# A change to a kernel

A Trainium2 kernel in raw Bass. Each change is traced through the code before it is run; then its result is given, and at the end why.

## The inputs

From the reference program:

~~~python
D_MODEL = 1024
BATCH = 1
SEQ = 256
DEPTH = 2
CHUNK = 64
N_MIXERS = 2
N_LAYERS_A = (DEPTH + 1) // 2
N_LAYERS_B = DEPTH // 2
SGU_BLOCK = 128
SGU_WIDTH = 2 * D_MODEL
SGU_GROUPS = 16
SGU_GROUP_DIM = SGU_WIDTH // SGU_GROUPS
RWKV_HEAD_DIM = 64
RWKV_HEADS = D_MODEL // RWKV_HEAD_DIM
DECAY_LORA = 64
AAA_LORA = 64
MV_LORA = 32
GATE_LORA = 128
FFN_HIDDEN = 4 * D_MODEL
RMS_EPS = 1e-6
LN_EPS = 1e-5
GN_EPS = 64e-5
DEPTH_2 = 1
ATTN_HEADS = 8
HEAD_DIM = 64
ATTN_WIDTH = ATTN_HEADS * HEAD_DIM
Q_BLOCK = 128
POOL_WINDOWS = (2, 4, 8, 16)
POOL_GROUPS = len(POOL_WINDOWS)
POOL_WIDTH = D_MODEL - ATTN_WIDTH
POOL_GROUP_DIM = POOL_WIDTH // POOL_GROUPS
IN_WIDTH = 3 * ATTN_WIDTH + ATTN_HEADS + POOL_WIDTH
N_EXPERT_GROUPS = 4
EXPERTS_PER_GROUP = 8
TOP_K_EXPERT = 2
D_EXPERT = 256
N_MOD = 6
EPS = 1e-6
NEG_INF = -1e30
FGATE_BIAS_INIT = 3.0
_drawn_inputs = setup_inputs
def setup_inputs(seed=0):
    out = dict(first_inputs(seed))
    for name, value in second_inputs(seed + 1).items():
        if name != "x":
            out[name + "_2"] = value
    return out
def setup_inputs(seed=0):
    import zlib
    import numpy as np
    out = dict(_drawn_inputs(seed))
    spreads = {}
    factors = {'sgu_b_in': 4.034,
     'sgu_ln_g': 3.485,
     'sgu_ln_b': 6.029,
     'rwkv_w_lora_a': 8.0,
     'rwkv_w_lora_b': 8.0,
     'rwkv_a0': 3.892,
     'rwkv_k_k': 4.035,
     'rwkv_k_a': 3.482,
     'rwkv_ln_g': 4.721,
     'rwkv_ln_b': 7.67,
     'norm_mix_g_2': 8.0,
     'norm_ffn_g_2': 4.723,
     'norm_final_g_2': 8.534,
     'b_fgate_2': 37.508,
     'pool_scale_2': 2.828,
     'b_router_group_2': 8.0,
     'b_router_expert_2': 8.0}
    for name, (base, spread) in spreads.items():
        noise = np.random.default_rng([zlib.crc32(name.encode()), seed]).standard_normal(out[name].shape)
        drawn = base * np.exp(spread * noise) if base else spread * noise
        out[name] = __import__('jax').numpy.asarray(drawn.astype(out[name].dtype))
    for name, factor in factors.items():
        out[name] = (out[name] * factor).astype(out[name].dtype)
    return out
~~~

## The kernel

This version passes the check below. Parts that the changes do not touch are left out, as marked.

~~~python
from contextlib import ExitStack
import numpy as np
import concourse.bass as bass
from concourse import mybir
F32 = mybir.dt.float32
F32R = mybir.dt.float32r
ALU = mybir.AluOpType
ACT = mybir.ActivationFunctionType
AX = mybir.AxisListType
P = 128
SEQ, D = 256, 1024
TT = SEQ // P
KT = D // P
SGU = 2 * D
SG = SGU // P
FFN = 4 * D
HEADS, HD = 16, 64
CH = 64
NCH = SEQ // CH
AH = 8
# ... lines 21 to 27 stand in the diff
NMOD = 6
CAP = 32
FOUR = 4
OCT = 8 * CAP
EXTRA = 16
# ... lines 33 to 35 left out
RING = 4
AHEAD = 3
SLOT = 2048
STAGES = [("sgu_v", 8), ("sgu_u", 8), ("sgu_out", 8), ("ffn0", 32), ("rwkv_k", 4), ("rwkv_r", 4),
          ("rwkv_v", 4), ("rwkv_o", 4), ("ffn1", 32), ("in2", 8), ("out2", 4)]
FIRST, PIECES = {}, 0
for _name, _count in STAGES:
    FIRST[_name] = PIECES
# ... lines 44 to 78 left out
    half = np.arange(P)[:, None] // HD
# ... lines 80 to 85 left out
def pool_matrices():
    out = np.zeros((PG, SEQ, SEQ), np.float32)
    for g, w in enumerate(WINDOWS):
        for t in range(SEQ):
            lo = max(0, t - w + 1)
# ... lines 91 to 99 left out
    rows = np.zeros((P, 2 + AH // 2))
# ... lines 101 to 116 left out
def build(nc, a, out):
    with ExitStack() as ctx:
        sems = {}
        def sem(name):
            if name not in sems:
                sems[name] = ctx.enter_context(nc.semaphore(name))
            return sems[name]
# ... lines 124 to 130 left out
        raw = [sb(f"raw{i}", SLOT) for i in range(RING)]
        whi = [sb(f"whi{i}", SLOT, F32R) for i in range(RING)]
        wlo = [sb(f"wlo{i}", SLOT, F32R) for i in range(RING)]
        X = sb("X", TT * D)
# ... lines 135 to 145 left out
        Xv = X[:, :].rearrange("p (t d) -> p t d", t=TT)
        def slot(i, n=1):
            return arena[:, i * SLOT:(i + n) * SLOT]
        def slot_r(name, i, cols, skip=0):
            return sb(name, cols, F32R, at=arena_at + 4 * (i * SLOT + skip))
        def tiles(ap, k=KT):
            return ap.rearrange("p (k t) -> p k t", k=k)
        def cc(name, lo=0, n=None):
            n = CST_WIDTH[name] if n is None else n
            return cst[:, CST[name] + lo:CST[name] + lo + n]
# ... lines 156 to 160 left out
        ss = small[:, 0:2]
        std = small[:, 6:8]
        eps = small[:, 60:61]
# ... lines 164 to 225 left out
        cum = s_c[:, 3 * P:3 * P + TT * SEQ].rearrange("p (t n) -> p t n", t=TT)
        f_cols = s_c[:, 3 * P + TT * SEQ:]
        cact = scr[:, 8:16]
# ... lines 229 to 234 stand in the diff
        x_normal = tiles(slot(9), TT)
        rstd_first = scr[:, 80:82]
        ss_first, std_first, eps_first = scr[:, 82:84], scr[:, 84:86], scr[:, 86:88]
        qT, kT = tiles(slot(5)[:, 0:1024], 4), tiles(slot(5)[:, 1024:2048], 4)
        vtm, utm = tiles(slot(6)[:, 0:1024], TT), tiles(slot(6)[:, 1024:2048], TT)
        poolm = slot(7).rearrange("p (t g n) -> p t g n", t=TT, g=PG)
        f_at = 11 * SLOT
# ... lines 242 to 283 left out
        Yh, Yl = slot_r("Yh", 0, D), slot_r("Yl", 0, D, D)
        XhT, XlT = tiles(Hh[:, :], TT), tiles(Hl[:, :], TT)
        def by_rows(t):
            return Xv[:, t, :].rearrange("p (j k) -> p k j", k=KT)
        C2h, C2l = slot_r("C2h", 8, SLOT), slot_r("C2l", 9, SLOT)
        C2hT, C2lT = tiles(C2h[:, :]), tiles(C2l[:, :])
        ro = arena[:, 11 * SLOT:11 * SLOT + D]
        ps = ctx.enter_context(nc.psum_tensor("ps", [P, 8, 512], F32))
        x_part, acc_done = sem("x_part"), sem("acc_done")
# ... lines 293 to 298 stand in the diff
        hi_done, lo_done, used = sem("hi_done"), sem("lo_done"), sem("pieces_done")
# ... lines 300 to 318 stand in the diff
        def krows(w):
            return w.rearrange("(k p) n -> p k n", p=P)
        ffn_w1 = [krows(a["ffn_w1"][i]) for i in range(2)]
        ffn_w2 = [krows(a["ffn_w2"][i]) for i in range(2)]
# ... lines 323 to 325 left out
        def _(sp):
            def load(n, src, i=None, k=KT, per=0):
                if i is not None:
                    sp.wait_ge(lo_done, i * per + (n - RING + 1))
                elif n >= RING:
                    sp.wait_ge(*low_of(n - RING))
                sp.dma_start(piece(raw, n, k), src).then_inc(raw_in[n % RING], 16)
            sp.dma_start(Xv[:, 0, :], a["x"][0][0:P, :]).then_inc(sem("x_in0"), 16)
            sp.dma_start(ident, a["consts"][:, CST["ident"]:CST["ident"] + P]).then_inc(sem("ident_in"), 16)
            sp.dma_start(Xv[:, 1, :], a["x"][0][P:SEQ, :]).then_inc(sem("x_in1"), 16)
            sp.dma_start(col[:, :], a["cols"]).then_inc(sem("col_in"), 16)
# ... lines 337 to 346 left out
            with sp.Fori(0, ROUNDS) as i:
                for j in range(2):
                    load(n + j, ffn_w1[0][:, :, bass.ds(i * 512 + 256 * j, 256)], i, per=4)
                for j in range(2):
                    load(n + 2 + j, ffn_w2[0][:, bass.ds(i * 4 + 2 * j, 2), :], i, k=2, per=4)
            def ffn1_load(r, j):
                sp.wait_ge(*(low_of_round(r - 1, j) if r else low_of(FFN1 + j - RING)))
                src = (ffn_w1[1][:, :, 512 * r + 256 * j:512 * r + 256 * (j + 1)] if j < 2 else
# ... lines 355 to 364 stand in the diff
                for c in range(4):
                    if name == "rwkv_v":
                        load(FIRST[name] + c, w[:, 4 * (c % 2):4 * (c % 2) + 4, 512 * (c // 2):512 * (c // 2 + 1)], k=4)
                    else:
                        load(FIRST[name] + c, w[:, :, 256 * c:256 * (c + 1)])
            w = krows(a["rwkv_w_o"][0])
            for c in range(4):
                load(FIRST["rwkv_o"] + c, w[:, 2 * c:2 * c + 2, :], k=2)
# ... lines 373 to 400 left out
            def gate_part_ahead(b, step, v):
                sp.dma_start(gate_ahead[b][step % 2].rearrange("p (o n) -> p o n", o=1),
                             w_expert[0][:, bass.ds(v, 1), :]).then_inc(sem(f"w_ahead{step % 2}"), 16)
            def four_loads(step, v, after_next=None):
                sp.wait_ge(sem("expert_gate_mm"), step)
# ... lines 406 to 413 left out
                sp.wait_ge(sem("gate_up_mm"), step)
                for b in range(FOUR):
                    expert_part(1, b, v[b])
                sp.wait_ge(sem("down_mm"), 2 * step)
                for b in range(FOUR):
                    expert_part(2, b, v[b])
            sp.wait_ge(sem("pool_mm"), 4)
            gate_part_ahead(0, 1, FOUR)
            for b in range(4):
                for j in range(3):
                    n = 3 * b + j
                    if n < RING:
                        sp.wait_ge(*low_of(PIECES - RING + n))
                    else:
                        sp.wait_ge(used, PIECES - RING + n % RING + 1)
# ... lines 429 to 432 left out
            sp.wait_ge(sem("position_mm"), 1)
            gate_part_ahead(1, 1, FOUR + 1)
            last = EXPERTS // FOUR - 1
# ... lines 436 to 438 left out
            sp.wait_ge(sem("moe_index"), 1)
# ... lines 440 to 446 left out
            for t in range(TT):
                sp.wait_ge(sem("out_ready"), t + 1)
                sp.dma_start(out[0][P * t:P * (t + 1), :], Xv[:, t, :]).then_inc(sem("out_done"), 16)
            sp.wait_ge(sem("out_done"), 16 * TT)
        @block.gpsimd
        def _(pool):
            def lo(n, i=None):
                pool.wait_ge(hi_done, n + 1 if i is None else i * RING + (n + 1))
                pool.tensor_tensor(wlo[n % RING][:, :], raw[n % RING][:, :],
                                   whi[n % RING][:, :].bitcast(F32), ALU.subtract).then_inc(lo_done, 1)
            pool.wait_ge(lo_done, 1)
            for n in range(1, RING):
                lo(n)
            with pool.Fori(1, MIX // RING) as i:
# ... lines 461 to 466 stand in the diff
                pool.tensor_copy(ap.rearrange("p t h (s two) -> p (t h) s two", two=2)[:, :, :, odd],
                                 cc("ident64").rearrange("p (s two) -> p s two", two=2)[:, :, odd].unsqueeze(1
# ... lines 469 to 471 left out
            for name in ("Arb", "Aak", "Ark"):
                dst, mask, copied = MASKED[name]
                pool.wait_ge(sem("mat_copied"), copied)
# ... lines 475 to 484 stand in the diff
        @block.scalar
        def _(act):
            def hi(n, i=0, per=0):
                if isinstance(i, int):
# ... lines 489 to 491 left out
                    act.wait_ge(raw_in[n % RING], 16 * (n // RING + 1))
                    if n >= RING:
                        act.wait_ge(used, n - RING + 1)
                else:
                    act.wait_ge(raw_in[n % RING], i * (16 * per // RING) + 16 * (n // RING + 1))
                    act.wait_ge(used, i * per + (n - RING + 1))
                act.activation(whi[n % RING][:, :], raw[n % RING][:, :], ACT.Copy).then_inc(hi_done, 1)
            def squares(m, version):
                for t in range(TT):
# ... lines 501 to 503 left out
                    else:
                        act.wait_ge(x_part, 4 * (version - 1) + 2 * t + 2)
                    act.activation(tiles(slot(4), 2)[:, t, :], Xv[:, t, :], ACT.Square, scale=D ** -0.5,
                                   accum_out=ss[:, t:t + 1]).then_inc(sem("norm_ss"), 1)
                    act.wait_ge(sem("norm_ss"), TT * nth(m) + t - 1)
                    act.activation(std[:, t:t + 1], ss[:, t:t + 1], ACT.Sqrt, bias=eps).then_inc(sem("norm_std"), 1)
# ... lines 510 to 542 left out
            for c in range(8):
# ... lines 544 to 549 left out
                if c == 2:
                    act.wait_ge(sem("to_root"), 1)
                    act.activation(rstd, rec, ACT.Sqrt).then_inc(sem("root"), 1)
            def gate_hi(q):
                act.wait_ge(sem("gate_prod"), q + 1)
                if q >= 2:
                    act.wait_ge(used, FIRST["sgu_out"] + q - 1)
# ... lines 557 to 564 left out
            def ffn(layer, n):
# ... lines 566 to 568 left out
                if layer == 1:
# ... lines 570 to 574 left out
                    act.activation(cact, col[:, COL["c"]:COL["c"] + KT], ACT.Sigmoid).then_inc(sem("c_sigmoid"), 1)
# ... lines 576 to 581 left out
                def step(i):
                    for j in range(4):
                        if j < 2:
                            act.wait_ge(used, i * 4 + (n + j + 1))
                            r = slot(4)[:, 512 * j:512 * (j + 1)]
                            act.activation(r, ps[:, 4 + j, :], ACT.Relu).then_inc(sem("ffn_relu"), 1)
                            act.wait_ge(sem("ffn_relu"), i * 2 + (16 * layer + j + 1))
                            act.activation(Fh[:, 512 * j:512 * (j + 1)], r, ACT.Square).then_inc(sem("ffn_hi"), 1)
                        if isinstance(i, int) and layer == 1 and j == 3:
                            continue
                        hi(n + j + AHEAD, i, per=4)
# ... lines 593 to 603 left out
                act.activation(one_less[:, 0:24], mu[:, 24:48], ACT.Copy, scale=-1.0, bias=1.0).then_inc(sem("lora_mid"), 1)
# ... lines 605 to 616 left out
            def rwkv():
# ... lines 618 to 620 left out
                def high(p):
                    for q in range(4):
# ... lines 623 to 625 left out
                        elif p:
                            act.wait_ge(used, MIX + 4 * p)
# ... lines 628 to 643 left out
                def k_copies(c):
                    act.wait_ge(used, MIX + c + 1)
# ... lines 646 to 653 left out
                def r_copies(c):
                    act.wait_ge(used, MIX + 4 + c + 1)
# ... lines 656 to 663 left out
                act.activation(slot(5), slot(5), ACT.Exp, scale=-KAPPA).then_inc(sem("decay"), 1)
                act.wait_ge(sem("kk_sum_mm"), 1)
                act.activation(r_norm, ps[0:HEADS, 3, 0:SEQ], ACT.Sqrt).then_inc(sem("root"), 1)
# ... lines 667 to 673 left out
                act.activation(slot(1), slot(6), ACT.Exp, scale=KAPPA).then_inc(sem("decay"), 1)
                act.wait_ge(sem("k_products"), 1)
                for j in range(KT):
                    ins = act.activation(r_a[:, j, :], r_a[:, j, :], ACT.Identity, scale=colv("k_a", j),
                                         bias=one_less[:, 24 + j:25 + j])
                ins.then_inc(sem("a_new"), 1)
                act.wait_ge(sem("decay"), 2)
                act.activation(slot(6), slot(6), ACT.Exp, scale=-KAPPA).then_inc(sem("decay"), 1)
                for half in range(2):
                    act.wait_ge(used, MIX + 8 + 2 * half + 2)
# ... lines 684 to 732 left out
                for pair in ((0, 1), (2, 3)):
# ... lines 734 to 737 left out
                    for b in pair:
                        act.wait_ge(sem("gn_var"), b + 1)
                        act.activation(gst[:, 32 + 8 * b:40 + 8 * b], gst[:, 64 + 8 * b:72 + 8 * b], ACT.Sqrt, bias=gn_eps,
                                       scale=1.0 / HD).then_inc(sem("gn_std"), 1)
# ... lines 742 to 745 left out
                for c in range(2, 4 + AHEAD):
                    hi(FIRST["rwkv_o"] + c)
            ffn(0, FIRST["ffn0"])
            def gates_and_mixer():
                act.wait_ge(sem("ada_used"), 27)
                act.dma_start(gates[:, 0, :], a["b_ada_2"][:, 2 * D:3 * D].to_broadcast([P, D])
                              ).then_inc(sem("gate_in"), 16)
                act.dma_start(gates[:, 1, :], a["b_ada_2"][:, 5 * D:6 * D].to_broadcast([P, D])
                              ).then_inc(sem("gate_in"), 16)
                for t in range(TT):
# ... lines 756 to 771 stand in the diff
                    if j % 2 == 0:
                        act.wait_ge(sem("norm_tp"), 4 * 4 + j // 2 + 1)
                    src = ps[:, 4 + j // 2, 256 * (j % 2):256 * (j % 2 + 1)]
                    ins = act.activation(HhT[:, j, :], src, ACT.Identity, scale=gain2[:, j:j + 1], bias=modcol[:, j:j + 1])
                    if j % 2 == 0:
                        act.activation(src, src, ACT.Identity, scale=gain2[:, j:j + 1], bias=modcol[:, j:j + 1])
# ... lines 778 to 780 left out
                act.wait_ge(sem("gate_mm"), 9)
                act.dma_start(slot(7), a["pool_matrices"]).then_inc(sem("pool_in"), 16)
                IN, OUT = FIRST["in2"], FIRST["out2"]
                for c in range(4):
                    act.wait_ge(used, IN + c + 1)
                    act.activation((qT if c < 2 else kT)[:, 2 * (c % 2):2 * (c % 2) + 2, :],
                                   ps[:, 4 + c, :].rearrange("p (f n) -> p f n", f=2), ACT.Copy,
                                   scale=HD ** -0.5 if c < 2 else 1.0).then_inc(sem("in2_copied"), 1)
                    hi(IN + c + AHEAD)
                    if c == 0:
                        act.wait_ge(sem("f_mm"), 1)
                        act.activation(f_e, ps[0:FR, 7, 0:SEQ], ACT.Abs, bias=colv("b_f", 0)[0:FR]).then_inc(sem("f_ln"), 1)
                        act.wait_ge(sem("f_ln"), 1)
                        act.activation(f_e, f_e, ACT.Exp, scale=-1.0).then_inc(sem("f_ln"), 1)
                        act.wait_ge(sem("f_ln"), 2)
                        act.activation(f_e, f_e, ACT.Ln, bias=1.0).then_inc(sem("f_ln"), 1)
                def exponentials(p):
                    for h in (2 * p, 2 * p + 1):
                        act.wait_ge(sem("att_max"), h + 1)
                        for t, at in ((0, slice(0, P)), (1, slice(P, 3 * P))):
                            ins = act.activation(prob(h)[:, at], ps[:, 2 * (p % 2) + h % 2, at], ACT.Exp,
                                                 bias=att_max[:, 2 * h + t:2 * h + t + 1],
                                                 accum_out=att_sum[:, t, h:h + 1])
# ... lines 804 to 882 left out
        def _(dve):
            chained = [0]
            chain = sem("dve_chain")
            def do(ins):
                chained[0] += 1
                ins.then_inc(chain, 1)
            def settle():
                dve.wait_ge(chain, chained[0])
            def scales(m):
                for t in range(TT):
                    dve.wait_ge(sem("norm_std"), TT * nth(m) + t - 1)
                    do(dve.reciprocal(rstd[:, t:t + 1], std[:, t:t + 1]))
                    settle()
                    if m == 5:
                        dve.tensor_scalar(tiles(x_normal[:, t, :]), by_rows(t), rstd[:, t:t + 1], None, ALU.mult
                                          ).then_inc(sem("norm_xn"), 1)
                    else:
                        dve.tensor_scalar(tiles(diag[:, :], TT)[:, t, :], ident, rstd[:, t:t + 1], None, ALU.mult
                                          ).then_inc(sem("norm_xn"), 1)
            def lows(m, gain):
                for j in range(KT):
                    dve.wait_ge(sem("norm_hi"), 4 * m + j // 2 + 1)
# ... lines 905 to 913 stand in the diff
                        dve.wait_ge(used, last)
                    dve.tensor_tensor(part(b), ps[:, b, :], part(b), ALU.add).then_inc(x_part, 1)
            do(dve.memset(eps, EPS))
            dve.memset(zeros, 0.0).then_inc(sem("zeros"), 1)
            dve.wait_ge(sem("ident_in"), 16)
            scales(0)
            dve.wait_ge(hi_done, 1)
            dve.tensor_tensor(wlo[0][:, :], raw[0][:, :], whi[0][:, :].bitcast(F32), ALU.subtract).then_inc(lo_done, 1)
# ... lines 922 to 934 left out
            dve.memset(tiles(wsT, SG)[CH:P, :, 0:CH], 0.0).then_inc(sem("ws_masked"), 1)
# ... lines 936 to 954 left out
            for t in range(TT):
                dve.tensor_scalar(v[:, t, :], v[:, t, :], bna[:, 2 * t:2 * t + 1], rstd[:, t:t + 1],
                                  ALU.subtract, ALU.mult).then_inc(sem("v_norm"), 1)
            dve.wait_ge(sem("gate_b"), 1)
            uT = slot(8, 2).rearrange("p (g t) -> p g t", g=SG)
            def gate_product(q):
                both = ps[:, 4 + q % 4, :]
                dve.wait_ge(sem("gate_mm"), q + 1)
                for g in (2 * q, 2 * q + 1):
                    s_ = both[:, 256 * (g % 2):256 * (g % 2 + 1)].rearrange("p (n i) -> p n i", n=TT)
# ... lines 965 to 971 left out
            def gate_low(q):
                at = slice(512 * (q % 2), 512 * (q % 2) + 512)
                dve.wait_ge(sem("gate_hi"), q + 1)
                dve.tensor_tensor(Al[:, at], ps[:, 4 + q % 4, :], Ah[:, at].bitcast(F32), ALU.subtract
                                  ).then_inc(sem("gate_y"), 1)
            gate_product(0)
            for q in range(8):
# ... lines 979 to 985 stand in the diff
                lows(m, lambda j: colv(f"norm_ffn{layer}", j))
                def squared(i, j):
                    r, hidden = slot(4)[:, 512 * j:512 * (j + 1)], ps[:, 4 + j, :]
                    dve.wait_ge(sem("ffn_relu"), i * 2 + (16 * layer + j + 1))
                    dve.tensor_tensor(hidden, hidden, r, ALU.mult).then_inc(sem("ffn_sq"), 1)
                    dve.wait_ge(sem("ffn_sq"), i * 2 + (16 * layer + j + 1))
                    dve.wait_ge(sem("ffn_hi"), i * 2 + (16 * layer + j + 1))
                    dve.tensor_tensor(Fl[:, 512 * j:512 * (j + 1)], hidden, Fh[:, 512 * j:512 * (j + 1)].bitcast(F32),
                                      ALU.subtract).then_inc(sem("ffn_hid"), 1)
                if layer == 1:
                    dve.memset(scr[:, 0:1], 0.0).then_inc(sem("ada_used"), 3)
# ... lines 997 to 1059 stand in the diff
                scales(2)
                for j in range(KT):
                    dve.wait_ge(sem("norm_hi"), 4 * 2 + j // 2 + 1)
                    do(dve.tensor_tensor(r_xx[:, j, 1:SEQ], r_h[:, j, 0:SEQ - 1], r_h[:, j, 1:SEQ], ALU.subtract))
# ... lines 1064 to 1075 left out
                def low(p):
                    for q in range(4):
                        at = slice(512 * q, 512 * (q + 1))
                        dve.wait_ge(sem("xs_hi"), 4 * p + q + 1)
                        dve.tensor_tensor(Hl[:, at], slot(4)[:, at], Hh[:, at].bitcast(F32), ALU.subtract
                                          ).then_inc(sem("xs_low"), 1)
                def weight_low(n):
                    dve.wait_ge(hi_done, n + 1)
                    dve.tensor_tensor(wlo[n % RING][:, :], raw[n % RING][:, :], whi[n % RING][:, :].bitcast(F32), ALU.subtract
                                      ).then_inc(lo_vector, 1)
                mix(0, 1)
                dve.wait_ge(sem("xs"), 4)
                low(0)
                weight_low(MIX + 1)
                weight_low(MIX + 3)
                dve.wait_ge(sem("xs_low"), 4)
                mix(1, 0)
                dve.wait_ge(sem("lora_sigmoid"), 4)
                for j in range(KT):
                    do(dve.tensor_tensor_scan(r_cum[:, j, :], cc("not_chunk_start"), r_sg[:, j, :], 0.0,
# ... lines 1096 to 1103 stand in the diff
                dve.wait_ge(sem("root"), 2)
                do(dve.tensor_scalar(r_norm, r_norm, 1e-12, None, ALU.max))
                settle()
                dve.reciprocal(r_norm, r_norm).then_inc(sem("kk_rinv"), 1)
                weight_low(MIX + 9)
# ... lines 1109 to 1147 left out
                for step in range(4):
                    name, t, first = MATRIX_STEPS[step]
                    dve.wait_ge(sem("mat_mm"), step + 1)
                    if name == "M":
                        src = [ps[:, first + g, :].rearrange("p (h s) -> p h s", h=8) for g in range(2)]
                        unit = blocks(wide(cc("ident64")), 0, 0)
# ... lines 1154 to 1178 left out
                mean, var, std = gst[:, 0:32], gst[:, 64:96], gst[:, 32:64]
# ... lines 1180 to 1183 left out
                def beside(lv, i):
# ... lines 1185 to 1194 left out
                    if lv == 3:
# ... lines 1196 to 1198 left out
                        dve.tensor_tensor(v, v, per_eight(mean, i), ALU.subtract).then_inc(sem("v_parts"), 1)
# ... lines 1200 to 1249 left out
                for pair in ((0, 1), (2, 3)):
# ... lines 1251 to 1253 left out
                    for b in pair:
# ... lines 1255 to 1258 left out
                        dve.tensor_tensor(heads(2)[:, b // 2, b % 2::2, :],
                                          ps[:, (b + 2) % 4, :].rearrange("p (h s) -> p h s", h=8),
                                          per_eight(std, b), ALU.mult).then_inc(sem("y_out"), 1)
# ... lines 1262 to 1269 left out
                def low(q):
                    dve.wait_ge(sem("y_hi"), q + 1)
                    dve.tensor_tensor(ClT[:, 2 * q:2 * q + 2, :], ps[:, 4 + q, :].rearrange("p (f n) -> p f n", f=2),
                                      ChT[:, 2 * q:2 * q + 2, :].bitcast(F32), ALU.subtract).then_inc(sem("rwkv_T"), 1)
                gated(0)
                for q in range(4):
# ... lines 1276 to 1284 stand in the diff
                do(dve.tensor_tensor(modcol[:, at:at + 2 * KT], ps[:, 7, at:at + 2 * KT],
                                     col[:, COL["b_ada"] + at:COL["b_ada"] + at + 2 * KT], ALU.add))
                settle()
                do(dve.scalar_tensor_tensor(gain2[:, 8 * m:8 * m + 8], modcol[:, 24 * m + 8:24 * m + 16], 1.0,
                                            col[:, COL[name]:COL[name] + 8], ALU.add, ALU.mult))
                settle()
                dve.memset(scr[:, 0:1], 0.0).then_inc(sem("modcol"), 1)
            def gate_rows():
                dve.wait_ge(sem("gate_in"), 32)
                dve.wait_ge(sem("gate_mm"), 9)
# ... lines 1295 to 1298 left out
            def gated_add(before, last):
                tmp = tiles(slot(4), 4)
                for b in range(4):
                    if b < 3:
                        dve.wait_ge(acc_done, before + b + 1)
                    else:
                        dve.wait_ge(used, last)
                    do(dve.tensor_tensor(tmp[:, b, :], ps[:, b, :], gates[:, 0, 512 * (b % 2):512 * (b % 2 + 1)],
                                         ALU.mult))
                    settle()
# ... lines 1309 to 1324 stand in the diff
                    j = 2 * q + 1
                    do(dve.tensor_scalar(src[:, 1, :], src[:, 1, :], gain2[:, j:j + 1], modcol[:, j:j + 1], ALU.mult, ALU.add))
                    for f in range(2):
                        if f:
                            settle()
                        dve.tensor_tensor(HlT[:, 2 * q + f, :], src[:, f, :], HhT[:, 2 * q + f, :].bitcast(F32), ALU.subtract
# ... lines 1331 to 1340 left out
                do(dve.tensor_tensor_scan(F, cc("ones", 0, 1)[0:FR].to_broadcast([FR, SEQ]), z, 0.0, ALU.mult, ALU.add))
# ... lines 1342 to 1403 left out
                for j in range(2):
                    dve.wait_ge(sem("c2_hi"), 4 + j + 1)
                    dve.tensor_tensor(C2l[:, 512 * j:512 * (j + 1)], ps[:, 6 + j, :], C2h[:, 512 * j:512 * (j + 1)].bitcast(F32),
                                      ALU.subtract).then_inc(sem("c2_lo"), 1)
                settle()
                gated_add(ACC_BEFORE["out2"], PIECES)
            def moe():
# ... lines 1411 to 1423 left out
                def step(*args, **kw):
                    do(dve.tensor_tensor(*args, **kw))
                    settle()
# ... lines 1427 to 1438 left out
                dve.tensor_tensor(gexp, lg, spread(gmax, NG), ALU.subtract).then_inc(sem("ro_logits"), 1)
# ... lines 1440 to 1450 left out
                dve.tensor_tensor(e2, m2, m1, ALU.subtract).then_inc(sem("ro_logits"), 1)
# ... lines 1452 to 1458 left out
                index = ro[:, 968:968 + EXTRA]
# ... lines 1460 to 1482 left out
                do(dve.tensor_tensor_scan(upto, cc("ones", 0, EXPERTS), extra, 0.0, ALU.mult, ALU.add))
# ... lines 1484 to 1535 left out
                dve.tensor_copy(Yl[:, :], zeros_bf[:, 0:1].to_broadcast([P, D])).then_inc(sem("Y_lo"), 1)
# ... lines 1537 to 1593 left out
                for b in range(4):
                    dve.wait_ge(sem("moe_done"), b + 1)
                    dve.tensor_tensor(part(b), ps[:, b, :], part(b), ALU.add).then_inc(x_part, 1)
                dve.wait_ge(sem("fin_in"), 32)
                for t in range(TT):
                    dve.wait_ge(sem("norm_std"), TT * nth("g") + t - 1)
# ... lines 1600 to 1603 left out
            def transposed_split(name, dh, dl):
                for q in range(4):
# ... lines 1606 to 1610 left out
                    dve.tensor_tensor(dl[:, both, :], src, dh[:, both, :].bitcast(F32),
                                      ALU.subtract).then_inc(sem(f"{name}_T"), 1)
# ... lines 1613 to 1618 left out
        def _(pe):
# ... lines 1620 to 1623 left out
            def have(n, i=None, per=0):
                if i is None:
                    pe.wait_ge(*low_of(n))
                else:
                    pe.wait_ge(lo_done, i * per + (n + 1))
# ... lines 1629 to 1718 left out
            def gate(q):
# ... lines 1720 to 1724 left out
                ins.then_inc(sem("gate_mm"), 1)
# ... lines 1726 to 1730 left out
            for q in range(8):
                n = have(FIRST["sgu_out"] + q)
                pe.wait_ge(sem("gate_y"), q + 1)
                at = slice(512 * (q % 2), 512 * (q % 2) + 512)
                accumulate(n, tiles(Ah[:, at], 2), tiles(Al[:, at], 2), q == 0, q == 7, q == 7)
                if q + 4 < 8:
                    gate(q + 4)
            def ffn(layer, base):
                m = 1 if layer == 0 else 3
# ... lines 1740 to 1746 stand in the diff
                            pe.wait_ge(lo_done, i * 4 + (n + 1))
                        else:
                            pe.wait_ge(*low_of_round(i, j))
                        if j < 2:
                            feature_tiles(n, 4 + j, HhT, HlT, h_ready if j == 0 else None).then_inc(used, 1)
                        else:
# ... lines 1753 to 1775 stand in the diff
                        for t in range(TT):
                            ins = pe.transpose(ps[:, 4 + q, 256 * (j % 2) + P * t:256 * (j % 2) + P * (t + 1)],
                                               src[:, t, P * j:P * (j + 1)], ident)
# ... lines 1779 to 1783 left out
            def rwkv():
# ... lines 1785 to 1805 left out
                def mixed_ready(p):
                    return lambda k: pe.wait_ge(sem("xs_low"), 4 * p + k // 2 + 1) if k % 2 == 0 else None
# ... lines 1808 to 2072 left out
                for c in range(4):
                    n = have(FIRST["rwkv_o"] + c)
                    pe.wait_ge(sem("rwkv_T"), c + 1)
# ... lines 2076 to 2090 stand in the diff
                        c = slice(FR * k, FR * (k + 1))
                        ins = mm3(ps[0:FR, 7, 0:SEQ], wf[0][:, c], wf[1][:, c], HhT[:, k, :], HlT[:, k, :], k == 0, k == KT - 1)
                    ins.then_inc(sem("f_mm"), 1)
# ... lines 2094 to 2157 left out
                def columns(c, t):
# ... lines 2159 to 2322 left out
def kernel(**inputs):
    import concourse.bacc as bacc
    from concourse.bass_utils import run_bass_kernel_spmd
    def columns(v):
# ... lines 2327 to 2330 left out
    parts = {"norm_mix0": g["norm_mix_g"][0], "norm_mix1": g["norm_mix_g"][1],
# ... lines 2332 to 2364 left out
~~~

## The check

Each version is built for the chip and then run in the instruction-level simulator with its race detector on. The run must end, and the outputs must be finite and agree with the reference within bounds. A version can fail by a data race, a semaphore race, a deadlock, NaN or inf, wrong values, a read of memory that it has not written, or a refusal by the build. The simulator fills memory that was never written with NaN and refuses most reads of bytes that still belong to an earlier tile. The race detector takes semaphore waits and drains, with what follows from them, as order. Queue order serves between TensorE's matmuls and transposes, except in the row-tile case below; on another engine it does not order a compute instruction's write after an earlier compute instruction's read, whatever the distance. It also counts as data races, when nothing orders them, two engines on one PSUM bank and 32-partition quadrant, reads included; two matmuls from different row tiles of one tiling mode into one bank and quadrant; and two Pool instructions in which different Q7 cores both read or both write the same 16 partitions, the cores being counted from each operand's start partition. A wait on an engine's compute instruction covers its earlier compute instructions. Most reads of SBUF or PSUM bytes last written under another tensor's name are refused, padding included.

## Change 1, to the kernel above

~~~diff
--- before.py
+++ after.py
@@ -21,7 +21,7 @@
 AW = AH * HD
 PG = 4
 WINDOWS = (2, 4, 8, 16)
-NORMS = [0, 1, 2, 3, "f", 4, 5, "g"]
+NORMS = [0, 1, 2, 3, 4, "f", 5, "g"]
 NG, NE = 4, 8
 EXPERTS = NG * NE
 DE = 256
@@ -229,6 +229,10 @@
         modcol = scr[:, 16:64]
         gain2 = scr[:, 64:80]
         macc = slot(5, 3)
+        ADA = ((0, 1), (3, 4), (2, 5))
+        def modulation_rows(section):
+            at = [s_ for pair in ADA for s_ in pair].index(section)
+            return macc[:, D * at:D * (at + 1)]
         gates = slot(10).rearrange("p (m d) -> p m d", m=2)
         finrow_first, finrow = arena[:, 11 * SLOT:11 * SLOT + D], slot(10)[:, 0:D]
         scaled_x = tiles(slot(9), TT)
@@ -293,6 +297,8 @@
         ACC_BEFORE = {"sgu_out": 0, "ffn0": 3, "rwkv_o": 27, "ffn1": 30, "out2": 54}
         def nth(m):
             return NORMS.index(m) + 1
+        def first_sum(t):
+            return TT * NORMS.index(4) + 2 * t + 1
         def part(b):
             return Xv[:, b // 2, 512 * (b % 2):512 * (b % 2 + 1)]
         raw_in = [sem(f"raw_in{i}") for i in range(RING)]
@@ -300,19 +306,12 @@
         lo_vector = sem("lo_vector")
         FFN1, IN2, ROUNDS = FIRST["ffn1"], FIRST["in2"], FFN // 512
         MIX, MIX_OUT = FIRST["rwkv_k"], FIRST["rwkv_o"]
-        BY_VECTOR = (MIX_OUT - MIX) // 2
+        BY_VECTOR = sorted([*range(MIX + 1, MIX_OUT, 2), *range(MIX_OUT + 2, IN2 + 1)])
         def low_of(n):
-            if n < MIX:
-                return lo_done, n + 1
-            if n < MIX_OUT:
-                return (lo_vector, (n - MIX) // 2 + 1) if n % 2 else (lo_done, MIX + (n - MIX) // 2 + 1)
-            if n < FFN1:
-                return lo_done, n + 1 - BY_VECTOR
-            if n >= IN2:
-                return lo_done, n + 1 - 4 * ROUNDS - BY_VECTOR
-            return low_of_round((n - FFN1) // 4, (n - FFN1) % 4)
+            earlier = sum(v < n for v in BY_VECTOR)
+            return (lo_vector, earlier + 1) if n in BY_VECTOR else (lo_done, n - earlier + 1)
         def low_of_round(r, j):
-            return lo_vector, r * 4 + (BY_VECTOR + j + 1)
+            return lo_vector, r * 4 + (BY_VECTOR.index(FFN1) + j + 1)
         def piece(ring, n, k):
             return ring[n % RING][:, :].rearrange("p (k n) -> p k n", k=k)
         block = ctx.enter_context(nc.Block())
@@ -355,10 +354,10 @@
                        ffn_w2[1][:, 4 * r + 2 * (j - 2):4 * r + 2 * (j - 1), :])
                 sp.dma_start(piece(raw, FFN1 + j, KT if j < 2 else 2), src).then_inc(raw_in[j], 16)
             def ada_load(r, j):
-                rows, section = (r, 1) if j == 2 else (2 * (r % 4) + j, 2 * (r // 4))
+                sections, k = ADA[(3 * r + j) // KT], (3 * r + j) % KT
+                src = krows(a["w_ada_2"][0])[:, k, :].rearrange("p (s d) -> p s d", s=NMOD)
                 sp.wait_ge(sem("ada_used"), 3 * r + j + 1)
-                sp.dma_start(tiles(slot(8 + j), 1),
-                             krows(a["w_ada_2"][0])[:, rows:rows + 1, SLOT * section:SLOT * (section + 1)]
+                sp.dma_start(tiles(slot(8 + j), 2), src[:, sections[0]:sections[1] + 1:sections[1] - sections[0], :]
                              ).then_inc(sem(f"ada_in{j}"), 16)
             for name, which in (("rwkv_k", 1), ("rwkv_r", 0), ("rwkv_v", 2)):
                 w = krows(a["rwkv_w_rkv"][0, which])
@@ -461,6 +460,8 @@
                 for n in range(RING):
                     lo(n, i)
             for n in range(MIX, MIX_OUT, 2):
+                if n == MIX + 6:
+                    pool.wait_ge(sem("xs_low"), 8)
                 lo(n)
             pool.wait_ge(used, FIRST["rwkv_o"])
             for ap, odd in ((r_X, 1), (r_Y, 0)):
@@ -475,10 +476,8 @@
                 all_heads = dst.rearrange("p t h s -> p (t h) s")
                 pool.tensor_tensor(all_heads, all_heads, cc(mask).unsqueeze(1).to_broadcast([P, TT * HEADS, CH]), ALU.mult
                                    ).then_inc(sem("mat_masked"), 1)
-            with pool.Fori(FIRST["rwkv_o"] // RING, FFN1 // RING) as i:
-                for n in range(RING):
-                    lo(n, i)
-            lo(IN2)
+            for n in range(MIX_OUT, MIX_OUT + 2):
+                lo(n)
             pool.wait_ge(sem("norm_xn"), TT * 5)
             for n in range(IN2 + 1, PIECES):
                 lo(n)
@@ -756,16 +755,15 @@
                     act.wait_ge(x_part, 4 * 3 + 2 * t + 2)
                     act.activation(tiles(slot(4), 2)[:, t, :], Xv[:, t, :], ACT.Square, scale=D ** -0.5,
                                    accum_out=ss_first[:, t:t + 1]).then_inc(sem("norm_ss"), 1)
-                    act.wait_ge(sem("norm_ss"), TT * nth("f") + t - 1)
-                    act.activation(std_first[:, t:t + 1], ss_first[:, t:t + 1], ACT.Sqrt, bias=eps
-                                   ).then_inc(sem("norm_std"), 1)
-                for t in range(TT):
                     act.wait_ge(sem("scaled_x"), t + 1)
                     act.activation(tiles(slot(4), 2)[:, t, :], scaled_x[:, t, :], ACT.Square, scale=D ** -0.5,
                                    accum_out=ss[:, t:t + 1]).then_inc(sem("norm_ss"), 1)
-                    act.wait_ge(sem("norm_ss"), TT * nth(4) + t - 1)
+                    act.wait_ge(sem("norm_ss"), first_sum(t) + 1)
                     act.wait_ge(sem("eps_first"), t + 1)
                     act.activation(std[:, t:t + 1], ss[:, t:t + 1], ACT.Sqrt, bias=eps_first[:, t:t + 1]
+                                   ).then_inc(sem("norm_std"), 1)
+                for t in range(TT):
+                    act.activation(std_first[:, t:t + 1], ss_first[:, t:t + 1], ACT.Sqrt, bias=eps
                                    ).then_inc(sem("norm_std"), 1)
                 act.wait_ge(sem("modcol"), 2)
                 for j in range(KT):
@@ -905,9 +903,9 @@
                     dve.scalar_tensor_tensor(HlT[:, j, :], ps[:, 4 + j // 2, 256 * (j % 2):256 * (j % 2 + 1)], gain(j),
                                              HhT[:, j, :].bitcast(F32), ALU.mult, ALU.subtract
                                              ).then_inc(sem("norm_h"), 1)
-            def add_to_x(name, last):
+            def add_to_x(name, parts, last):
                 before = ACC_BEFORE[name] + (21 if name in ("ffn0", "ffn1") else 0)
-                for b in range(4):
+                for b in parts:
                     if b < 3:
                         dve.wait_ge(acc_done, before + b + 1)
                     else:
@@ -979,7 +977,7 @@
                 if q + 1 < 8:
                     gate_product(q + 1)
                 gate_low(q)
-            add_to_x("sgu_out", FIRST["ffn0"])
+            add_to_x("sgu_out", range(4), FIRST["ffn0"])
             def ffn(layer):
                 m = 1 if layer == 0 else 3
                 scales(m)
@@ -997,63 +995,55 @@
                     dve.wait_ge(sem("c_sigmoid"), 1)
                     do(dve.tensor_tensor(cact, cact, col[:, COL["c"]:COL["c"] + KT], ALU.mult))
                     settle()
-                def low(i, j, ahead=0):
-                    n = j
-                    dve.wait_ge(hi_done, i * 4 + (4 * ahead + FFN1 + j + 1))
-                    dve.tensor_tensor(wlo[n][:, :], raw[n][:, :], whi[n][:, :].bitcast(F32), ALU.subtract
+                def low(n):
+                    dve.wait_ge(hi_done, n + 1)
+                    dve.tensor_tensor(wlo[n % RING][:, :], raw[n % RING][:, :], whi[n % RING][:, :].bitcast(F32), ALU.subtract
                                       ).then_inc(lo_vector, 1)
-                def ada(half, i, j):
-                    at = 1 if j == 2 else 2 * half
+                def ada(r, j):
+                    unit = 3 * r + j
+                    at, k = unit // KT, unit % KT
                     section, buf = macc[:, SLOT * at:SLOT * (at + 1)], slot(8 + j)
-                    dve.wait_ge(sem(f"ada_in{j}"), i * 16 + 16)
-                    if isinstance(i, int):
-                        k = i if j == 2 else 2 * (i - 4 * half) + j
-                        factor, opens = cact[:, k:k + 1], k == 0
+                    dve.wait_ge(sem(f"ada_in{j}"), 16 * r + 16)
+                    if k == 0:
+                        ins = dve.tensor_scalar(section, buf, cact[:, k:k + 1], None, ALU.mult)
                     else:
-                        factor, opens = cact[:, bass.ds(i if j == 2 else i * 2 + (j - 8 * half), 1)], False
-                    if not opens:
-                        dve.wait_ge(sem("ada_used"), i * 3 + (j + 3))
-                    if opens:
-                        ins = dve.tensor_scalar(section, buf, factor, None, ALU.mult)
-                    else:
-                        ins = dve.scalar_tensor_tensor(section, buf, factor, section, ALU.mult, ALU.add)
+                        dve.wait_ge(sem("ada_used"), unit + 3)
+                        ins = dve.scalar_tensor_tensor(section, buf, cact[:, k:k + 1], section, ALU.mult, ALU.add)
                     ins.then_inc(sem("ada_used"), 1)
-                def step(i, half=0, last=False):
-                    squared(i, 0)
-                    if layer == 1:
-                        low(i, 3)
-                        ada(half, i, 0)
-                    squared(i, 1)
-                    if layer == 1:
-                        if not last:
-                            low(i, 0, 1)
-                        ada(half, i, 1)
-                        if not last:
-                            low(i, 1, 1)
-                        ada(half, i, 2)
-                        if not last:
-                            low(i, 2, 1)
+                def round_of_ffn1(r):
+                    following = FFN1 + 4 * (r + 1)
+                    squared(r, 0)
+                    low(FFN1 + 4 * r + 3)
+                    ada(r, 0)
+                    squared(r, 1)
+                    low(following)
+                    ada(r, 1)
+                    if following < IN2:
+                        low(following + 1)
+                    ada(r, 2)
+                    if following < IN2:
+                        low(following + 2)
                 if layer == 1:
-                    low(0, 2)
-                    step(0)
-                    with dve.Fori(1, 4) as i:
-                        step(i)
-                    step(4, 1)
-                    step(5, 1)
+                    low(FFN1 + 2)
+                    for r in range(6):
+                        round_of_ffn1(r)
                     modulation(0)
                     dve.tensor_copy(wf_both[:, :], zeros_bf[:, 0:1].to_broadcast([P, 2 * KT * FR])).then_inc(sem("wf_low"), 1)
-                    step(6, 1)
+                    round_of_ffn1(6)
+                    modulation(1)
                     dve.wait_ge(sem("wf_low"), 1)
                     for odd in range(2):
                         dve.wait_ge(sem("c_sigmoid"), 2 + odd)
                         dve.tensor_tensor(wf_part(1, odd), w_f, wf_part(0, odd).bitcast(F32), ALU.subtract
                                           ).then_inc(sem("wf_low"), 1)
-                    step(7, 1, True)
+                    round_of_ffn1(7)
                 else:
-                    step(0)
+                    squared(0, 0)
+                    squared(0, 1)
                     with dve.Fori(1, FFN // 512) as i:
-                        step(i)
-                add_to_x(f"ffn{layer}", FIRST["rwkv_k"] if layer == 0 else FIRST["in2"])
+                        squared(i, 0)
+                        squared(i, 1)
+                    add_to_x("ffn0", range(4), FIRST["rwkv_k"])
             def flat(t):
                 return t.rearrange("p k t -> p (k t)")
             def rwkv():
@@ -1096,8 +1086,8 @@
                                               ALU.mult, ALU.add))
                 settle()
                 dve.tensor_tensor(slot(5), slot(6), slot(5), ALU.subtract).then_inc(sem("cum_excl"), 1)
+                weight_low(MIX + 5)
                 low(1)
-                weight_low(MIX + 5)
                 dve.wait_ge(sem("xs_low"), 8)
                 mix(2, 2)
                 weight_low(MIX + 7)
@@ -1276,9 +1266,9 @@
                     if q + 1 < 4:
                         gated(q + 1)
                     low(q)
-                weight_low(FFN1)
-                weight_low(FFN1 + 1)
-                add_to_x("rwkv_o", FIRST["ffn1"])
+                for n in (MIX_OUT + 2, MIX_OUT + 3, FFN1, FFN1 + 1):
+                    weight_low(n)
+                add_to_x("rwkv_o", range(4), FIRST["ffn1"])
             def modulation(m):
                 at, name = 3 * KT * m, ("norm_mix2", "norm_ffn2")[m]
                 dve.wait_ge(sem("ada_mm"), m + 1)
@@ -1309,16 +1299,23 @@
                     dve.tensor_tensor(part(b), part(b), tmp[:, b, :], ALU.add).then_inc(x_part, 1)
             def mixer2():
                 dve.wait_ge(sem("fin_in"), 16)
-                for t in range(TT):
+                def scaled(t):
                     dve.wait_ge(x_part, 4 * 3 + 2 * t + 2)
                     dve.tensor_tensor(scaled_x[:, t, :], Xv[:, t, :], finrow_first, ALU.mult).then_inc(sem("scaled_x"), 1)
-                for t in range(TT):
-                    dve.wait_ge(sem("norm_std"), TT * nth("f") + t - 1)
+                def eps_of_first(t):
+                    dve.wait_ge(sem("norm_ss"), first_sum(t))
                     dve.tensor_scalar(eps_first[:, t:t + 1], ss_first[:, t:t + 1], EPS, EPS * EPS, ALU.mult, ALU.add
                                       ).then_inc(sem("eps_first"), 1)
+                add_to_x("ffn1", range(0, 2), IN2)
+                scaled(0)
+                add_to_x("ffn1", range(2, 3), IN2)
+                eps_of_first(0)
+                add_to_x("ffn1", range(3, 4), IN2)
+                scaled(1)
+                eps_of_first(1)
+                scales(4)
+                dve.wait_ge(sem("norm_std"), TT * nth("f") + TT - 2)
                 do(dve.reciprocal(rstd_first, std_first))
-                modulation(1)
-                scales(4)
                 for q in range(KT // 2):
                     dve.wait_ge(sem("norm_hi"), 4 * 4 + q + 1)
                     src = ps[:, 4 + q, :].rearrange("p (f n) -> p f n", f=2)
@@ -1740,7 +1737,7 @@
                 h_ready = norm(m)
                 for b in range(4):
                     pe.matmul(ps[:, b, :], zeros, zero_cols, start=True, stop=False, skip_group_check=True)
-                def step(i):
+                def step(i, columns=None):
                     for j in range(4):
                         n = base + j
                         if layer == 0:
@@ -1753,23 +1750,29 @@
                             pe.wait_ge(sem("ffn_hid"), i * 2 + (16 * layer + j - 1))
                             at = slice(512 * (j - 2), 512 * (j - 1))
                             accumulate(n, tiles(Fh[:, at], 2), tiles(Fl[:, at], 2), False, False, j == 3)
+                        if columns is not None:
+                            ada_products(columns[4 * j:4 * j + 4], j == 3)
                 if layer == 0:
                     with pe.Fori(0, ROUNDS) as i:
                         step(i)
                 else:
-                    with pe.Fori(0, 5) as i:
+                    with pe.Fori(0, 3) as i:
                         step(i)
-                    pe.wait_ge(sem("ada_used"), 3 + 4 * 3)
-                    ada_products(range(2 * KT))
-                    with pe.Fori(5, ROUNDS) as i:
+                    pe.wait_ge(sem("ada_used"), 3 + KT)
+                    step(3, range(2 * KT))
+                    with pe.Fori(4, 6) as i:
                         step(i)
-            def ada_products(columns):
+                    pe.wait_ge(sem("ada_used"), 3 + 2 * KT)
+                    step(6, range(3 * KT, 5 * KT))
+                    step(7)
+            def ada_products(columns, last):
                 for j in columns:
                     section, k = j // KT, j % KT
-                    rows = macc[:, D * section:D * (section + 1)]
+                    rows = modulation_rows(section)
                     rows = rows.rearrange("p (j k) -> p k j" if section >= 3 else "p (k j) -> p k j", k=KT)[:, k, :]
                     ins = pe.matmul(ps[:, 7, j:j + 1], rows, cc("ones")[:, 0:1], start=True, stop=True)
-                ins.then_inc(sem("ada_mm"), 1)
+                if last:
+                    ins.then_inc(sem("ada_mm"), 1)
             def transposes(name, src):
                 for q in range(4):
                     for j in (2 * q, 2 * q + 1):
@@ -2076,15 +2079,14 @@
                     accumulate(n, ChT[:, 2 * c:2 * c + 2, :], ClT[:, 2 * c:2 * c + 2, :], c == 0, c == 3, c == 3)
             def mixer2():
                 ones = cc("ones")
-                pe.wait_ge(sem("ada_used"), 3 + 8 * 3)
-                ada_products(range(3 * KT, 5 * KT))
+                pe.wait_ge(sem("ada_used"), 3 + 3 * KT)
+                for b in range(4):
+                    pe.wait_ge(x_part, 4 * 3 + b + 1)
+                    ins = pe.matmul(ps[:, b, :], ones, modulation_rows(2 if b < 2 else 5)[:, 512 * (b % 2):512 * (b % 2 + 1)],
+                                    start=True, stop=True)
+                ins.then_inc(sem("gate_mm"), 1)
                 pe.wait_ge(sem("modcol"), 2)
                 h_ready = norm(4)
-                pe.wait_ge(x_part, 4 * 4)
-                for b in range(4):
-                    at = (2 if b < 2 else 5) * D + 512 * (b % 2)
-                    ins = pe.matmul(ps[:, b, :], ones, macc[:, at:at + 512], start=True, stop=True)
-                ins.then_inc(sem("gate_mm"), 1)
                 def f_gate():
                     pe.wait_ge(sem("wf_low"), 3)
                     for k in range(KT):
~~~

### Trace

1. The diff in order:
 - `NORMS` swaps "f" and 4.
 - `ADA` and `modulation_rows` lay `macc` (slots 5 to 7) out as sections 0,1,3,4,2,5.
 - `first_sum` names `norm_ss` counts.
 - `BY_VECTOR` becomes a list; `low_of` and `low_of_round` are rebuilt on it.
 - `ada_load` loads one k-row of two sections into slot 8+j.
 - Pool waits on `xs_low` 8 before piece 62 and gives up pieces 70, 71 and 104.
 - ScalarE interleaves the two norms' squares and roots.
 - `add_to_x` takes parts.
 - VectorE unrolls ffn1, with `modulation(0)` after round 5 and `modulation(1)` after round 6.
 - `weight_low(MIX + 5)` moves before `low(1)`.
 - VectorE takes pieces 70 and 71, and `mixer2` is reordered.
 - TensorE issues `ada_products` in quarters inside steps 3 and 6 (PSUM bank 7), and the gate products move ahead of norm 4.

2. Pieces: MIX=56, MIX_OUT=68, FFN1=72, IN2=104, PIECES=116. `BY_VECTOR` is 57,59,61,63,65,67,70,71,72..104, 41 entries. `low_of(70)` gives `lo_vector` 7, and `low_of_round(0,0)` gives 9. VectorE issues 70,71,72,73, then `low(74)`, then per round 75+4r, 76+4r and, while following<104, 77+4r and 78+4r. Round 7 issues 103 and 104. Every count matches its issue place. `low_of(105)` is `lo_done` 105-41+1=65, and Pool (with the one first piece of VectorE) has signalled 65 non-vector pieces by then. The numbering closes.

3. Can `weight_low(70)` to `weight_low(73)` stall? ScalarE's `hi(72)` needs `used` 69, from piece 68, whose low part is Pool's and which needs `rwkv_T` 1. `hi(73)` needs `used` 70, from piece 69, also Pool's. Neither needs a later VectorE instruction. No cycle.

4. Pool's wait on `xs_low` 8: the fourth increment of `low(1)` needs `xs_hi` 8, and `high(1)` needs `used` 60, so the k pieces. None of these needs piece 62's low part. `weight_low(61)` now precedes `low(1)` and needs `hi_done` 62; `hi(61)` needs `used` 58. Its exact place on ScalarE is left out, but no printed line makes it depend on `low(1)`.

5. Ada loads: unit u=3r+j, with u from 0 to 23. Unit 0 is sections 0,1 with k=0; unit 16 (r=5, j=1) is sections 2,5 with slice 2:6:3, two rows of 1024, matching `tiles(slot(9),2)`. The load waits `ada_used` u+1. With the initial 3, that means unit u-3, the earlier reader of the same slot, has finished. Accumulation waits `ada_used` unit+3, so all earlier units are done. Pair 2 opens slot 7 at unit 16, later than before. Rows match `modulation_rows`: section 3 at 2D, section 2 at 4D, section 5 at 5D.

6. Does `scaled(0)` overwrite slot 9 after an unordered VectorE read? It waits `x_part` 14, its own engine's increment from the second part of the add, which covers the earlier `ada` reads. This closes.

7. Norms: `first_sum(0)`=9 and `first_sum(1)`=11; ScalarE issues sums 9 (first), 10 (scaled), 11, 12. `scales(4)` waits `norm_std` 9 and 10. The first-norm roots are 11 and 12, and VectorE waits 12+2-2=12 before reading `std_first`. `eps_first` waits on the sum it reads. Gate products write bank b only after `x_part` 13+b, the add that read that bank. These counts hold.

8. TensorE in ffn1, bank 7. Step 3 waits `ada_used` 11 (units 0 to 7) and writes columns 0 to 15 of `ps[:, 7, ...]`, four after each piece, with `ada_mm` 1 at j=3. VectorE's `modulation(0)` waits `ada_mm` 1 and reads `ps[:, 7, 0:16]`, after `round_of_ffn1(5)`. That direction is ordered.

9. Question: what keeps TensorE's second batch away from that read? The code is `pe.wait_ge(sem("ada_used"), 3 + 2 * KT)` and then `step(6, range(3 * KT, 5 * KT))`. The value 19 means units 0 to 15. Unit 15 is r=5, j=0, which VectorE finishes in round 5 before `squared(5,1)`, so before `modulation(0)`.
 Step 6, j=0 then waits `low_of_round(6,0)`, which is 24+8+0+1=33, signalled by `low(96)`. In round 5 following=72+24=96, and `low(following)` comes right after `squared(5,1)`, also before `modulation(0)`.
 `feature_tiles` goes to bank 4 with `None` for its readiness, and `ada_products(columns[0:4], False)` then writes `ps[:, 7, 24:28]`.

10. Step 6, j=1 waits 34, `low(97)`, issued between `ada(5,1)` and `ada(5,2)`, again before the modulation. It writes columns 28 to 31 of bank 7. Only j=2 and j=3 wait on `ffn_hid` for round 6, which VectorE signals after `modulation(0)`. TensorE never waits `modcol` 1 here; its `modcol` wait is for 2, in `mixer2`.
 The waits carried over from step 5 are `ffn_hid` for round 5 and the lows up to 95, all earlier. So eight matmuls into bank 7 stand unordered against the VectorE read of bank 7 on all partitions.

11. Do disjoint columns excuse it? The Trainium skill's page on PSUM says a TensorE write and a VectorE read of one bank and quadrant collide even on disjoint columns, and the check counts it as a race. In the former code the second batch waited `ada_used` 27, whose last unit comes after `modulation(0)` on VectorE. That order is what the new wait of 19 drops.

12. Remaining: `modulation(1)` waits `ada_mm` 2, signalled at step 6, j=3, which needs `low(99)` and `ffn_hid` of round 6, both issued earlier in round 6. There is no cycle. Norm 4's transposes into bank 7 follow `modcol` 2.

13. No build or deadlock fault shows, and the values would be right because the columns are disjoint. The fault met first is the bank 7 conflict between the first half of step 6's ada products and `modulation(0)`, missing an ordering edge on every schedule. The forecast is a data race.

Verdict before the run: it fails with a data race (chance of passing: 7 in 100).

### Result

The version failed with a data race.

~~~text
PsumBankConflict: PSUM bank conflict (core 0): PE WRITE(ps) and the earlier DVE READ(ps) both use PSUM bank 7, partitions 0-31, and nothing orders them: the earlier instruction is DVE instruction #453 and engine PE is only synchronized with DVE instructions through #448.
Prior Instruction I-2897 : DVE TensorTensor wait:S[ada_mm]>=1 out=[dt.float32@small_65_set+240:[[640, 128], [1, 16]]] in=[dt.float32@ps_set+3584:[[4096, 128], [1, 16]], dt.float32@col_64_set+213:[[261, 128], [1, 16]]] op=AluOpType.add  update:S[dve_chain]++1
Current Instruction I-7720 :  PE Matmult out=[dt.float32@ps_set+3608:[[4096, 128], [1, 1]]] in=[dt.float32@cst_63_set+128:[[1256, 128], [1, 1]], dt.float32@arena_62_set+12288:[[23552, 128], [8, 128]]] start_tensor_calc=True stop_tensor_calc=True tile_size=(128, 128) tile_position=(0, 0) 
~~~

## Trying a fix

Steps 9 and 10 found this fault. DVE #453, reading `ps` bank 7 columns 0 to 15 after `ada_mm` 1, is `modulation(0)`; the PE write at `ps_set+3608` is column 24, step 6's first. PE's last synchronization reaches only #448. A wait on `modcol` 1 supplies the edge.

~~~diff
--- before.py
+++ after.py
@@ -1764,4 +1764,5 @@
                         step(i)
                     pe.wait_ge(sem("ada_used"), 3 + 2 * KT)
+                    pe.wait_ge(sem("modcol"), 1)
                     step(6, range(3 * KT, 5 * KT))
                     step(7)
~~~

`modcol` 1 follows the read on VectorE, so every product of step 6 is ordered after it. `modulation(0)` needs `ada_mm` 1 from step 3 and round 5, whose inputs TensorE has issued before the new wait, so no cycle appears. `modcol` 2 depends on `ada_mm` 2, signalled after this wait. The main risk is a second fault hidden behind the first, such as in the interleaved norm sums or the reordered `mixer2`. Chance of passing: 82 in 100.

The patched version failed with a data race.

~~~text
RaceCondition: Single-core race (core 0)
WRITE(arena_62) without proper synchronization with prior op WRITE(arena_62) which is Activation instruction #455, but this WRITE is only synchronized with Activation instructions through #451.
Prior Instruction I-1752 : ACT Activation wait:S[x_part]>=14 out=[dt.float32@arena_62_set+8192:[[23552, 128], [1, 1024]], dt.float32@small_65_set+306:[[640, 128], [1, 1]]] in=[dt.float32@X_61_set:[[2048, 128], [1, 1024]], 0, 0.03125, 0] func=ActivationFunctionType.Square  update:S[norm_ss]++1
Current Instruction I-1754 : ACT Activation wait:S[scaled_x]>=1 out=[dt.float32@arena_62_set+8192:[[23552, 128], [1, 1024]], dt.float32@small_65_set:[[640, 128], [1, 1]]] in=[dt.float32@arena_62_set+18432:[[23552, 128], [1, 1024]], 0, 0.03125, 0] func=ActivationFunctionType.Square  update:S[norm_ss]++1
~~~

### A second try, on top of the first

The run passes the bank 7 conflict, so the first fault is gone and another that it hid now shows. The prior write, Activation #455, is the Square of `Xv` for t=0 after `x_part` 14, counted as `norm_ss` 9. The current write is the Square of `scaled_x[:, 0, :]` after `scaled_x` 1. Both use `arena_62_set+8192`, which is `slot(4)` at 4 * 2048, as scratch output. `scaled(0)` waits only for `x_part` 14, so `scaled_x` 1 says nothing of #455; ScalarE is synchronized only through #451. The change removed the `norm_ss` wait and root that stood between the two squares. For t=1 the second half of `slot(4)` meets the same pair, with sum 11. A wait for `first_sum(t)` before each second square gives 9 and 11. The root's later wait for `first_sum(t) + 1` comes too late.

~~~diff
--- before.py
+++ after.py
@@ -756,4 +756,5 @@
                     act.activation(tiles(slot(4), 2)[:, t, :], Xv[:, t, :], ACT.Square, scale=D ** -0.5,
                                    accum_out=ss_first[:, t:t + 1]).then_inc(sem("norm_ss"), 1)
+                    act.wait_ge(sem("norm_ss"), first_sum(t))
                     act.wait_ge(sem("scaled_x"), t + 1)
                     act.activation(tiles(slot(4), 2)[:, t, :], scaled_x[:, t, :], ACT.Square, scale=D ** -0.5,
~~~

Each second square now follows the first square's completion on the same half of `slot(4)`. The sums still count 9, 10, 11, 12, and each new wait is for an increment already issued on ScalarE, so it can neither deadlock nor race with later ones. The deferred roots read `ss_first` after `norm_ss` 12, which covers both first sums. A further fault later in `mixer2` remains the main risk. Chance of passing: 84 in 100.

The patched version passed the check.

The run confirms that both lost orders are restored; it tests neither wait alone, and nothing was run on a chip. The patch cures both races and keeps the change. It gives up some overlap: all of step 6, its first `feature_tiles` into bank 4 included, now waits for `modulation(0)`, and the wait for `3 + 2 * KT` becomes redundant. A wait inside step 6, between its first `feature_tiles` and its first `ada_products`, would order the same pair (not run).

## Why change 1 failed

The first rule is bank and quadrant, not address; the check and the Trainium skill's PSUM page both state it. The previous code waited `3 + 8 * 3` = 27 before the second batch, and unit 23 follows `modulation(0)` on VectorE. The second rule is that two ScalarE writes to the same bytes need a wait that covers the first, or an explicit drain between them; queue order did not serve. The former loops had a wait for the first norm's own sum before any `scaled_x` square.

Results on a chip could be wrong for the first fault (not run): by the PSUM page, overlapping accesses raise `PSUM_COLLISION` and the read can return wrong data, even at disjoint columns. The second fault is between two scratch outputs: no printed line reads the squares left in `slot(4)`, only the sums in `ss_first` and `ss`, so, as far as the printed lines show, the order of those two writes does not change the outputs. The check asks for the wait all the same.

The trace in hindsight. The forecast of a data race was right, and steps 9 and 10 decided it. Step 11 correctly names the lost wait of 27. One slip in step 9: "with `None` for its readiness"; at j=0 the code passes `h_ready`, since it reads `h_ready if j == 0 else None`. Those are norm 3's waits, which come before this read, so the finding stands. Step 7 checks the counts of the norms, which hold, but misses that the two squares of one pass write the same half of `slot(4)` with no wait that covers the first. The run of the first try reported that pair once the bank 7 conflict was gone, so step 13 names the fault met first and not the only one. Steps 3, 4 and 10 lean partly on left-out lines of ScalarE or TensorE; for step 10 the message settles the doubt. The recounted piece numbers, 41 entries and `lo_done` 65, hold, and the patched version passed.

To carry over. When matmuls are moved earlier behind a smaller semaphore count, find the last instruction on the other engine which that count covers, and check that every read or write by that engine of the same PSUM bank and quadrant is that instruction or lies before it, is covered by another wait, or itself waits for the matmuls, even where the columns are disjoint. When two loops are merged, check also that, off TensorE, scratch outputs which share bytes still have between their writes a wait that covers the first, or on one engine an explicit drain.
